# A change to a kernel

A Trainium2 kernel in Tile. Each change is traced through the code before it is run; then its result is given, and at the end why.

## The inputs

From the reference program:

~~~python
D_MODEL = 1024
BATCH = 1
SEQ = 1024
DEPTH = 2
DEC_BATCH = 1
DEC_SEQ = 256
PAST_LEN = 128
GRID_W = 64
HEAD_DIM = 64
N_Q_HEADS = 8
N_KV_HEADS = 2
Q_PER_KV = N_Q_HEADS // N_KV_HEADS
Q_WIDTH = N_Q_HEADS * HEAD_DIM
KV_WIDTH = N_KV_HEADS * HEAD_DIM
SG_GROUPS = 8
SG_GROUP_DIM = 64
SG_WIDTH = SG_GROUPS * SG_GROUP_DIM
CHUNK = 128
Q_BLOCK = 128
D_FF = 2048
CONV_W = 3
ROPE_THETA = 10000.0
EPS = 1e-6
IN_WIDTH = Q_WIDTH + 2 * KV_WIDTH + 2 * SG_WIDTH + 2 * D_MODEL
kernel_name = "hybrid_gqa_gmlp_convffn_encoder"
_drawn_inputs = setup_inputs
def setup_inputs(seed: int = 0) -> dict:
    key = jax.random.key(seed)
    ks = jax.random.split(key, 20)
    f32 = jnp.float32
    def nrm(k, shape, fan_in):
        return jax.random.normal(k, shape, f32) * (fan_in ** -0.5)
    def gain(k, shape):
        return 1.0 + 0.02 * jax.random.normal(k, shape, f32)
    return {
        "x_prompt": jax.random.normal(ks[0], (BATCH, SEQ, D_MODEL), f32),
        "x_sample": jax.random.normal(ks[1], (DEC_BATCH, DEC_SEQ, D_MODEL), f32),
        "attn_norm_g": gain(ks[2], (DEPTH, D_MODEL)),
        "w_in": nrm(ks[3], (DEPTH, D_MODEL, IN_WIDTH), D_MODEL),
        "q_norm_g": gain(ks[4], (DEPTH, HEAD_DIM)),
        "k_norm_g": gain(ks[5], (DEPTH, HEAD_DIM)),
        "sg_norm_g": gain(ks[6], (DEPTH, SG_WIDTH)),
        "sg_w": nrm(ks[7], (DEPTH, SG_GROUPS, CHUNK, CHUNK), CHUNK),
        "sg_b": gain(ks[8], (DEPTH, SG_GROUPS, CHUNK)),
        "w_branch_a": nrm(ks[9], (DEPTH, Q_WIDTH, D_MODEL), Q_WIDTH),
        "w_branch_b": nrm(ks[10], (DEPTH, SG_WIDTH, D_MODEL), SG_WIDTH),
        "w_mix_out": nrm(ks[11], (DEPTH, D_MODEL, D_MODEL), D_MODEL),
        "ffn_norm_g": gain(ks[12], (DEPTH, D_MODEL)),
        "w_up": nrm(ks[13], (DEPTH, D_MODEL, 2 * D_FF), D_MODEL),
        "conv_w": nrm(ks[14], (DEPTH, CONV_W, 2 * D_FF), CONV_W),
        "conv_b": 0.02 * jax.random.normal(ks[15], (DEPTH, 2 * D_FF), f32),
        "w_down": nrm(ks[16], (DEPTH, D_FF, D_MODEL), D_FF),
        "final_norm_g": gain(ks[17], (D_MODEL,)),
    }
def setup_inputs(seed=0):
    import zlib
    import numpy as np
    out = dict(_drawn_inputs(seed))
    spreads = {}
    factors = {'attn_norm_g': 2.934,
     'q_norm_g': 8.0,
     'k_norm_g': 8.0,
     'sg_norm_g': 5.447,
     'sg_b': 5.84,
     'ffn_norm_g': 2.788,
     'conv_b': 2.707,
     'final_norm_g': 2.871}
    for name, (base, spread) in spreads.items():
        noise = np.random.default_rng([zlib.crc32(name.encode()), seed]).standard_normal(out[name].shape)
        drawn = base * np.exp(spread * noise) if base else spread * noise
        out[name] = __import__('jax').numpy.asarray(drawn.astype(out[name].dtype))
    for name, factor in factors.items():
        out[name] = (out[name] * factor).astype(out[name].dtype)
    return out
~~~

## The kernel

This version passes the check below. Parts that the changes do not touch are left out, as marked.

~~~python
import math
from contextlib import ExitStack
import numpy as np
import concourse.bass as bass
import concourse.tile as tile
from concourse import mybir
from concourse._compat import with_exitstack
from concourse.masks import make_identity
F32 = mybir.dt.float32
F32R = mybir.dt.float32r
AF = mybir.ActivationFunctionType
ALU = mybir.AluOpType
AX = mybir.AxisListType
P = 128
D = 1024
S_P, S_S = 1024, 256
NT = S_P + S_S
# ... lines 18 to 25 left out
GO = (0, 512, 1024)
GN = (512, 512, 256)
# ... lines 28 to 35 left out
class FM:
    def __init__(self, alloc, nk, dt, name):
        self.nk, self.dt, self.name, self.alloc = nk, dt, name, alloc
        self.slots = [None, None, None]
    def per(self, g):
        return min(self.nk, 2 if g < 2 else 4)
    def make(self, g):
        if self.slots[g] is None:
            per = self.per(g)
            self.slots[g] = [
                self.alloc([P, per, GN[g]], self.dt, f"{self.name}_{g}_{i}")
# ... lines 47 to 49 left out
    def slot(self, g, i):
        return self.slots[g][i]
# ... lines 52 to 65 left out
class SOp:
    def __init__(self, alloc, np, name):
        self.alloc, self.np, self.name = alloc, np, name
        self.a, self.b, self.c, self.d = ([None] * np for _ in range(4))
        self.s = None
    def pair(self, x, i):
        t = getattr(self, x)
        t[i] = [self.alloc([P, 2, 512], F32R, f"{self.name}{x}{j}{i}") for j in "hl"]
        return t[i]
    def b22(self, i):
        self.d[i] = self.alloc([P, 2, 512], F32R, f"{self.name}d{i}")
        return self.d[i]
    def sample(self):
        n = self.np // 2
        self.s = [[self.alloc([P, 4, 256], F32R, f"{self.name}s{j}{i}") for i in range(n)] for j in "hl"]
        return self.s
# ... lines 82 to 91 left out
def encoder_trunk(ctx, tc, xT, wts, sgw, sgb, cvec, qkg, rope, yT):
# ... lines 93 to 96 left out
    tpool = ctx.enter_context(tc.tile_pool(name="tpool", bufs=5))
# ... lines 98 to 100 left out
    def psum_layout(doubles):
        while psum:
            psum.pop().release()
        if doubles is None:
            return
        for n, bufs in (("p2", doubles), ("p1", 8 - 2 * doubles)):
            if bufs:
                psum.append(
# ... lines 109 to 114 left out
        return tpool.tile(shape, dt, name=name, tag="t")
    def two():
        return psum[0].tile([P, S_P], F32, name="two", tag="two")
# ... lines 118 to 138 left out
    class Weights:
# ... lines 140 to 146 left out
        def fetch(self, upto):
            while self.nst < min(upto, DEPTH * TILES_PER_LAYER):
                for _ in self.fetch_parts(1):
                    pass
        def fetch_parts(self, parts):
# ... lines 152 to 156 left out
            for j in range(parts):
                c = slice(j * n, (j + 1) * n)
                nc.sync.dma_start(out=t[:, c], in_=wts[i][:, c])
                yield
        def presum(self, eng=None):
# ... lines 162 to 165 left out
            eng = eng or nc.gpsimd
            ta, tb = self.st[r], self.st[r + 1]
            a11, a21, a12, a22 = ta[:, :512], ta[:, 512:], tb[:, :512], tb[:, 512:]
            eng.tensor_tensor(out=a22, in0=a21, in1=a22, op=ALU.add)
            eng.tensor_tensor(out=a21, in0=a11, in1=a21, op=ALU.subtract)
            eng.tensor_tensor(out=a11, in0=a22, in1=a11, op=ALU.subtract)
            eng.tensor_tensor(out=a12, in0=a12, in1=a11, op=ALU.subtract)
        def split(self, engs, parts=1):
            i = self.nsp
            kind, r = plan[i]
            src = r + (kind in "bd")
            self.fetch(src + 1)
            if kind == "c":
                self.presum()
            st = self.st[src]
            if kind in "pcd":
                self.st.pop(src)
# ... lines 183 to 187 left out
            for j in range(parts):
                c = slice(j * n, (j + 1) * n)
                nc.scalar.copy(out=hi[:, c], in_=st[:, c])
                engs[i % len(engs)].tensor_tensor(
                    out=lo[:, c], in0=st[:, c], in1=hi[:, c].bitcast(F32), op=ALU.subtract
# ... lines 193 to 195 left out
                yield
        def ensure(self, upto, engs=None):
            while self.nsp < min(upto, len(plan)):
                for _ in self.split(engs or (nc.gpsimd,)):
                    pass
        def __getitem__(self, i):
            return self.hl[i]
    W = Weights()
    both = (nc.vector, nc.gpsimd)
    def wk(i, j, n):
        hi, lo = W[i]
# ... lines 207 to 213 left out
    def split_lo(out, in_, hi, eng):
        eng.tensor_tensor(out=out, in0=in_, in1=hi.bitcast(F32), op=ALU.subtract)
    def rsqrt_small(dst, src, n):
        nc.gpsimd.tensor_tensor(out=dst, in0=src, in1=nhalf[:, :n], op=ALU.pow)
    deferred = []
    def pop_deferred():
        if deferred:
            deferred.pop(0)()
    def flush_deferred():
        while deferred:
            deferred.pop(0)()
    rstd_t = cpool.tile([P, 16], F32, name="rstd_t")
    class Norm:
# ... lines 227 to 230 left out
        def parts(self, g, k):
# ... lines 232 to 236 left out
            nc.vector.scalar_tensor_tensor(
                out=self.hlo.ch(g, k), in0=xs, scalar=gk, in1=hi.bitcast(F32),
                op0=ALU.mult, op1=ALU.subtract,
            )
        def squares(self, g, i, eng=None, later=False):
            n = GN[g]
            eng = eng or nc.gpsimd
            sq = talloc([P, 2, n], F32, f"sq{i}")
            if g < 2:
                src = self.x.slot(g, i)
            else:
                src = self.x.slot(2, i // 2)[:, 2 * (i % 2) : 2 * (i % 2) + 2, :]
            nc.scalar.activation(out=sq, in_=src, func=AF.Square)
            if i == 0:
                self.acc[g] = sq
            def add():
                acc = self.acc[g]
                if i > 0:
                    eng.tensor_tensor(out=acc, in0=acc, in1=sq, op=ALU.add)
                if i == 3:
                    eng.tensor_tensor(out=acc[:, 0], in0=acc[:, 0], in1=acc[:, 1], op=ALU.add)
# ... lines 258 to 260 left out
        def pair(self, g, i):
            if self.hhi is not None:
                self.parts(g, 2 * i)
                self.parts(g, 2 * i + 1)
            self.squares(g, i)
        def stat(self, g):
            n = GN[g]
            nt = n // P
            acc = self.acc.pop(g)
# ... lines 270 to 282 left out
        def spread(self, g):
# ... lines 284 to 287 left out
            nc.vector.tensor_tensor(
                out=r2[:, 1, :nt], in0=r, in1=r2[:, 0, :nt].bitcast(F32), op=ALU.subtract
# ... lines 290 to 296 left out
        def bcast(self, g):
            n = GN[g]
            ps = one()[:, :n]
            d = self.diag.pop(g)
# ... lines 301 to 308 left out
        def finish(self, g, y):
            n, per = GN[g], self.x.per(g)
            rb = self.rb[:, GO[g] : GO[g] + n]
            def step(k):
# ... lines 313 to 321 left out
                nc.sync.dma_start(
                    out=y[k * P : (k + 2) * P, GO[g] : GO[g] + n].rearrange("(c p) n -> p c n", p=P),
                    in_=self.x.slot(g, k // per)[:, o : o + 2],
# ... lines 325 to 336 left out
    def times(out, ps, in1):
        return [
            lambda: nc.vector.tensor_tensor(out=out[:, :S_P], in0=ps[0], in1=in1[:, :S_P], op=ALU.mult),
            lambda: nc.vector.tensor_tensor(
                out=out[:, S_P:], in0=ps[1][:, :S_S], in1=in1[:, S_P:], op=ALU.mult
            ),
        ]
    def run(fs):
        for f in fs:
            f()
    def token_rows(ps, t, wi, per, n):
        for k in range(8):
            token_k(ps, t, k, wi, per, n)
            yield k
# ... lines 351 to 355 left out
    def move_x(src, dst, xx, g, load, only=None):
        per = xx.per(g)
        for i in range(8 // per) if only is None else (only,):
            d = (src if load else dst)[i * per * P : (i + 1) * per * P, GO[g] : GO[g] + GN[g]].rearrange(
                "(c p) n -> p c n", p=P
            )
            if load:
                nc.sync.dma_start(out=xx.slot(g, i), in_=d)
            else:
                nc.sync.dma_start(out=d, in_=xx.slot(g, i))
# ... lines 366 to 370 left out
    first_tile = W.fetch_parts(2)
    for k in range(2):
# ... lines 373 to 375 left out
        next(first_tile)
    nc.sync.dma_start(out=cv[:, C_FFN:], in_=cvec[:, C_FFN:])
    for i in range(1, 4):
        move_x(xT, None, x, 0, True, only=i)
        W.fetch(min(i + 1, 3))
    first_split = W.split((nc.vector,), 2)
    for k in range(2):
        norm.parts(0, k)
        next(first_split)
    next(first_split, None)
    for i in range(1, 4):
        norm.parts(0, 2 * i)
        norm.parts(0, 2 * i + 1)
        W.ensure(i + 1, both)
# ... lines 390 to 393 left out
    for l in range(DEPTH):
# ... lines 395 to 406 left out
        W.ensure(wb0 + 4)
        vsn = [salloc([P, 2, 512], F32, f"vsn{t}") for t in range(NTILE // 2)]
        vps = {}
        def vs_mm(t, last=False):
            vps[t] = one()
            for k in token_rows(vps[t], t, wb0, 2, 512):
                if last and k % 2 == 1:
                    W.ensure(wb0 + 4 + k // 2 + 1, both)
        def vs_post(t):
            dst = vsn[t // 2][:, t % 2]
            nc.scalar.activation(
                out=dst, in_=vps.pop(t), func=AF.Gelu_apprx_tanh, scale=rstd_t[:, t : t + 1]
# ... lines 419 to 429 left out
        if l == 0:
# ... lines 431 to 437 left out
            for i in range(4):
                norm.pair(1, i)
# ... lines 440 to 450 left out
            for i in range(4):
                norm.pair(2, i)
# ... lines 453 to 491 left out
        def spatial(c, gu):
# ... lines 493 to 513 left out
            for g in range(3):
                hi = ushi.ch(g, c)
                src = gu[:, GO[g] : GO[g] + GN[g]]
                split_hi(hi, src)
                split_lo(uslo.ch(g, c), src, hi, nc.gpsimd)
        for c in range(4):
            wi = wb0 + 4 + c
            ps = feature_chunk(lambda k: wk(wi, k, P), hhi, hlo, 8)
            run(late)
            late = []
            W.ensure(wi + 4)
            gu = talloc([P, NT], F32, "gu")
            run(times(gu, ps, norm.rb))
# ... lines 527 to 530 left out
        for c in range(8):
# ... lines 532 to 534 left out
            if c % 2 == 0:
                W.ensure(gbi + 4)
            sg = talloc([P, NT], F32, "sgb")
            run(times(sg, ps, norm.rb))
            nc.scalar.activation(out=sg, in_=sg, func=AF.Sigmoid)
            ps = feature_chunk(lambda k: wk(wbi, (c % 2) * 4 + k, P), ushi, uslo, 4)
            if c % 2 == 1:
                W.ensure(gbi + 4)
            run(times(sg, ps, sg))
            d = dpool.tile([P, NT], F32, name=f"tbd{l}_{c}")
            nc.sync.dma_start(out=d, in_=sg)
            tb_d.append(d)
        ushi = uslo = None
        rA, rB = [], []
        for i in range(2):
# ... lines 550 to 558 left out
            rA.append(r[:, 0])
            rB.append(r[:, 1])
        base = wb0 + 20
        for c in range(8):
            ps = feature_chunk(lambda k: wk(base + c, k, P), hhi, hlo, 8)
            W.ensure(base + c + 4)
            sg = talloc([P, NT], F32, "sga")
            run(times(sg, ps, norm.rb))
            nc.scalar.activation(out=sg, in_=sg, func=AF.Sigmoid)
            d = dpool.tile([P, NT], F32, name=f"gad{l}_{c}")
            nc.sync.dma_start(out=d, in_=sg)
            ga_d.append(d)
        def rope1(src, nh, i, t, tmp):
            n = nh * HD
            pos = t if t < 8 else t - 8
            sq, t1 = tmp[:, 0:n], tmp[:, n : 2 * n]
            nc.scalar.activation(out=sq, in_=src, func=AF.Square, scale=rstd_t[:, t : t + 1])
            ss = smpool.tile([P, 8], F32, name="qss", tag="qss")
            r = smpool.tile([P, 8], F32, name="qr", tag="qr")
            t3 = t1.rearrange("p (h d) -> p h d", d=HD)
            rx = rstd_t[:, t : t + 1]
            nc.vector.tensor_tensor(
                out=t3, in0=src.rearrange("p (h d) -> p h d", d=HD),
# ... lines 582 to 593 left out
            s4 = src.rearrange("p (h f b d) -> p h f b d", f=2, b=2, d=16)
# ... lines 595 to 601 left out
            return (t1, sq), r[:, :nh]
        def rope2(ts, r, nh):
            t1, sq = ts
            nc.gpsimd.tensor_tensor(out=t1, in0=t1, in1=sq, op=ALU.add)
            t3 = t1.rearrange("p (h d) -> p h d", d=HD)
# ... lines 607 to 616 left out
        def first_queries(a, b):
            a.ps, b.ps = one(), one()
            for h in range(2):
                for job in (a, b):
                    for k in range(4 * h, 4 * h + 4):
                        token_k(job.ps, job.t, k, qi, 2, 512)
                    if h == 1 or job is b:
                        yield
        class QTile:
            def __init__(self, t):
                self.t = t
            def mm(self):
                self.ps = one()
                for _ in token_rows(self.ps, self.t, qi, 2, 512):
                    yield
# ... lines 632 to 636 left out
            def tr(self):
# ... lines 638 to 648 left out
                for j in range(2):
                    nc.vector.tensor_tensor(
                        out=q[halves[1 - j], :, j], in0=pst[halves[j]],
                        in1=q[halves[j], :, j].bitcast(F32), op=ALU.subtract,
                    )
                qT[self.t] = q.rearrange("p i j n -> p (i j) n")
        class KVTile:
            def __init__(self, t):
                self.t = t
            def mm(self):
                self.ps = one()
                for _ in token_rows(self.ps[:, :256], self.t, kvi, 4, 256):
                    pass
            def s1(self):
# ... lines 663 to 677 left out
                nc.vector.scalar_tensor_tensor(
                    out=dst[:, :, HD:P], in0=v3, scalar=rx, in1=dst[:, :, 0:HD].bitcast(F32),
                    op0=ALU.mult, op1=ALU.subtract,
# ... lines 681 to 683 left out
            def tr(self):
# ... lines 685 to 693 left out
                for h in range(2):
                    for j in range(2):
                        nc.vector.tensor_tensor(
                            out=k[h][j][halves[1 - j]], in0=pst[halves[h]],
                            in1=k[h][h][halves[h]].bitcast(F32), op=ALU.subtract,
                        )
        ohi, olo = FM(salloc, 4, F32R, "oh"), FM(salloc, 4, F32R, "ol")
        class Unit:
# ... lines 702 to 722 left out
            def expo(self, a):
# ... lines 724 to 729 left out
                s = smpool.tile([P, 1], F32, name="sm", tag="sm")
# ... lines 731 to 742 left out
            def transposes(self, a):
# ... lines 744 to 747 left out
                elif self.pT is None:
                    self.pT = []
                    for b in range(0, nb, 4):
                        n = min(4, nb)
                        self.pT.append(
                            [salloc([P, n, 256], F32R, "pTh"), salloc([P, n, 256], F32R, "pTl")]
                        )
                for b in range(0, nb, 4):
# ... lines 756 to 764 left out
                    nc.vector.tensor_tensor(
                        out=lo, in0=ps[:, :n], in1=hi.bitcast(F32), op=ALU.subtract
# ... lines 767 to 791 left out
            def out3(self):
# ... lines 793 to 798 left out
                nc.gpsimd.tensor_tensor(
                    out=olo.tok(self.t, self.hp), in0=ot[:, 1], in1=hi.bitcast(F32), op=ALU.subtract
# ... lines 801 to 830 left out
        W.ensure(qi + 2)
# ... lines 832 to 840 left out
        W.ensure(qi + 4, both)
        mm = first_queries(jobs[n], jobs[n + 1])
        next(mm)
        jobs[n - 2].tr()
        jobs[n - 1].s2()
        next(mm)
        jobs[n].s1()
        next(mm)
# ... lines 849 to 853 left out
        def do(c, i):
            nonlocal step
            if c == "m":
                if i not in mms:
                    mms[i] = jobs[i].mm()
                next(mms[i])
            elif c in "tu":
                jobs[i - 2].tr()
            elif c == "v":
                jobs[i - 1].tr()
            elif c in "23":
                jobs[i - 1].s2()
            elif c == "1":
                jobs[i].s1()
            elif i >= n + 3:
# ... lines 869 to 878 left out
        for n in range(step, nh):
            attention_step(n)
            if 24 <= n < 40:
                if n % 4 == 0:
                    prep = W.split((nc.gpsimd,), 4)
                next(prep)
# ... lines 885 to 905 left out
        def operand(n, name):
            out = []
            for g in range(2):
                out.append(FMR([salloc([P, 2, 512], F32R, f"{name}h{g}") for _ in range(n // 2)],
                               [salloc([P, 2, 512], F32R, f"{name}l{g}") for _ in range(n // 2)]))
            s2 = [salloc([P, 2, 2, 256], F32R, f"{name}2") for _ in range(n // 2)]
            out.append(FMR([a[:, 0] for a in s2], [a[:, 1] for a in s2]))
            return out
        def put(op, k, buf):
            for g in range(3):
                src = buf[:, GO[g] : GO[g] + GN[g]]
                split_hi(op[g].hi(k), src)
                split_lo(op[g].lo(k), src, op[g].hi(k), nc.gpsimd)
        def merge(c, tile_i, op, k, later, mid=None):
# ... lines 920 to 924 left out
            a, b = gates.pop(c)
# ... lines 926 to 929 left out
            fs = times(a, ps, a) + [
# ... lines 931 to 933 left out
            if later:
                deferred.extend(fs)
            else:
                run(fs)
# ... lines 938 to 946 left out
        def round_mid(op, tile_i, xx):
            wblock = lambda oc, k: wk(tile_i + oc // 4, (oc % 4) * 2 + k, P)
            for oc in range(8):
                for g in range(3):
                    accumulate(op, g, oc, wblock, xx)
                if oc % 4 == 3:
                    W.ensure(tile_i + oc // 4 + 4)
            flush_deferred()
        def round_last(op, tile_i, xx, nm, final=False, hook=None, order=None):
# ... lines 956 to 958 left out
            W.ensure(tile_i + n)
            order = order or ((0, 1, 2) if final else GORDER)
            eng = nc.vector if final else nc.gpsimd
            add = None
            for gi, g in enumerate(order):
                p = order[gi - 1] if gi else None
                for oc in range(8):
# ... lines 966 to 969 left out
                    if hook is not None:
                        hook(gi, g, oc)
                        continue
                    if final and gi and oc == 2:
                        nm.stat(p)
                        nm.spread(p)
                    if final and gi and oc == 3 + gi:
                        nm.bcast(p)
                        deferred.extend(nm.finish(p, yT))
                    if not final and gi == 1 and oc == 4:
                        nm.stat(p)
                    if oc % 2 == 1:
                        if nm.hhi is not None:
                            nm.parts(g, oc - 1)
                            nm.parts(g, oc)
                        if final:
                            add = nm.squares(g, oc // 2, eng, True)
                        elif gi > 0:
                            nm.squares(g, oc // 2, eng)
                    if not final and gi == 0 and oc == 7:
                        for i in range(4):
                            nm.squares(g, i, eng)
                    if not final and gi == 2 and oc == 1:
                        nm.spread(order[0])
                    if gi == 2 and oc % per == per - 1:
                        W.ensure(tile_i + 4 + oc // per + 1, (nc.vector,))
            if final:
                add()
                pop_deferred()
                nm.stat(2)
                flush_deferred()
                nm.spread(2)
                nm.bcast(2)
                run(nm.finish(2, yT))
            flush_deferred()
        load_gates(0)
        for g in range(3):
            x.make(g)
            move_x(xs_dram, None, x, g, True)
        wi = wb0 + 34
        m0 = operand(2, "m0")
        merge(0, wi, m0, 0, False, mid=last_pv)
        load_gates(1)
        units = heads = None
        merge(1, wi, m0, 1, False)
        W.ensure(wi + 4)
        m1 = operand(2, "m1")
        merge(2, wi + 1, m1, 0, False)
        merge(3, wi + 1, m1, 1, True)
        W.ensure(wi + 5)
        round_mid(m0, wi + 2, x)
        m0 = None
        m2 = operand(4, "m2")
        for c in range(4, 8):
            merge(c, wi + 4 + (c - 4) // 2, m2, c - 4, c == 7)
            if c % 2 == 1:
                W.ensure(wi + 8 + (c - 4) // 2)
        round_mid(m1, wi + 6, x)
        kG = vG = qT = m1 = None
        norm = Norm(x, C_FFN + 8 * l, None, None)
        hop = SOp(salloc, 4, "h")
        xs2 = dpool.tile([D, NT], F32, name="xmid")
        def hnorm(g, k):
            xk = x.ch(g, k)
            nc.vector.scalar_tensor_tensor(
                out=xk, in0=xk, scalar=cv[:, norm.gcol + k : norm.gcol + k + 1],
                in1=norm.rb[:, GO[g] : GO[g] + GN[g]], op0=ALU.mult, op1=ALU.mult,
            )
        def split2(t, src, eng):
            split_hi(t[0], src)
            split_lo(t[1], src, t[0], eng)
        def h_sample(i):
            for k in range(4 * i, 4 * i + 4):
                hnorm(2, k)
            if i == 0:
                hop.sample()
            split2((hop.s[0][i], hop.s[1][i]), x.slot(2, i), nc.gpsimd)
# ... lines 1047 to 1066 stand in the diff
            i = oc // 2
            if oc % 2 == 1 and not (g == 2 and oc % 4 == 1):
                move_x(None, xs2, x, g, False, only=i if g < 2 else oc // 4)
            if oc % 2 == 1:
                norm.squares(g, i, nc.gpsimd if gi == 2 and oc < 4 else nc.vector)
            if gi == 0:
                if oc % 2 == 1:
                    W.ensure(wi + 13 + i)
            elif gi == 1:
                if oc == 2:
                    norm.stat(1)
                elif oc == 3:
                    norm.spread(1)
                    W.presum()
                elif oc == 5:
                    norm.bcast(1)
                    W.ensure(wi + 17)
                elif oc > 5:
                    h_pair(1, oc - 6)
            else:
                if oc == 0:
                    norm.stat(2)
                    h_pair(1, 2)
                elif oc == 1:
                    norm.spread(2)
                    h_pair(1, 3)
                elif oc == 2:
                    norm.bcast(2)
                    h_sample(0)
                elif oc == 3:
                    h_sample(1)
                elif oc < 6:
                    for q in (2 * oc - 8, 2 * oc - 7):
                        b22(x.slot(1, q), q, hop, nc.gpsimd)
                    if oc == 5:
                        W.ensure(wi + 18)
        W.ahead = 4
        round_last(m2, wi + 8, x, norm, hook=h_hook, order=(1, 2, 0))
        wi += 12
        m2 = ohi = olo = None
        class Product:
            def __init__(self, v, b0, op):
                self.v, self.b0, self.op = v, b0, op
                self.x = self.y = self.z = self.s = None
            def w(self, what, i):
                t, half = LEFT[what]
                hi, lo = W[self.v[t]]
                o = half * 512 + (self.b0 + i) * P
                return hi[:, o : o + P], lo[:, o : o + P]
            def mm(self, out, left, right, more=False):
                for i in range(self.op.np):
                    whi, wlo = self.w(left, i)
                    bhi, blo = self.op.get(right, i)
                    mm3(out, whi, wlo, bhi, blo, not more and i == 0, i == self.op.np - 1, more)
            def first(self):
                self.x, self.y = one(), one()
                for i in range(self.op.np):
                    for out, left, right in ((self.x, "A11", "B11"), (self.y, "A12", "B21")):
                        mm3(out, *self.w(left, i), *self.op.get(right, i), i == 0, i == self.op.np - 1)
            def direct_steps(self):
                self.s = one()
                n = 2 * self.op.np
                for m, ws in enumerate((("A11", "A12"), ("A21", "A22"))):
                    out = self.s[:, 256 * m : 256 * m + 256]
                    for k in range(n):
                        mm3(out, *self.w(ws[k % 2], k // 2), *self.op.smp(k), k == 0, k == n - 1)
                        if k % (n // 2) == n // 2 - 1:
                            yield
            def direct(self):
                for _ in self.direct_steps():
                    pass
            def p6(self):
                self.mm(self.x, "S2", "T2", True)
            def p5(self):
                self.z = one()
                self.mm(self.z, "S1", "T1")
            def p7(self):
                self.mm(self.x, "S3", "T3", True)
            def p4(self):
                self.mm(self.y, "A22", "T4")
            def p3(self):
                self.mm(self.z, "S4", "B22", True)
        final = l == DEPTH - 1
        actd = dpool.tile([DFF, NT], F32, name="actd")
        class Up:
            def __init__(self, j, v):
                self.j, self.p = j, Product(v, 0, hop)
                self.raw = [None, None]
                self.raw_s = None
                self.dst = [None, None]
                self.tap = [None, None]
            def alloc_raw(self, m):
                if self.raw[m] is None:
                    if self.j == 0:
                        t = talloc([P, NT], F32, "raw")
                        self.raw[m] = t[:, :S_P]
                    else:
                        self.raw[m] = salloc([P, S_P], F32, "raw")
                return self.raw[m]
            def part(self, m, half):
                return self.alloc_raw(m)[:, 512 * half : 512 * half + 512]
            def snap(self, m, half):
                nc.scalar.copy(out=self.part(m, half), in_=self.p.x)
            def add(self, m, half, ps, src=None):
                o = self.part(m, half)
                nc.vector.tensor_tensor(out=o, in0=o if src is None else src, in1=ps, op=ALU.add)
            def sample(self):
                if self.raw_s is None:
                    self.raw_s = salloc([P, 2, S_S], F32, "raw_s")
                nc.scalar.copy(out=self.raw_s, in_=self.p.s.rearrange("p (m n) -> p m n", n=S_S))
            def c22(self):
                self.snap(1, 0)
                self.add(1, 1, self.p.z, self.part(1, 0))
            def c21(self):
                self.add(1, 0, self.p.y)
            def c12(self):
                self.add(0, 1, self.p.z)
            def conv(self, m):
                c = self.j + 16 * m
                c0 = C_CW + l * 96 + c
                w0, w1, w2 = (cv[:, c0 + 32 * i : c0 + 32 * i + 1] for i in range(3))
                bias = cv[:, C_CB + l * 32 + c : C_CB + l * 32 + c + 1]
                d = self.dst[m] = talloc([P, NT], F32, "conv")
                r, rs = self.raw[m], self.raw_s[:, m]
                nc.scalar.activation(out=d[:, :S_P], in_=r, func=AF.Identity, scale=w1, bias=bias)
# ... lines 1192 to 1198 stand in the diff
                        nc.vector.scalar_tensor_tensor(
# ... lines 1200 to 1206 stand in the diff
                g, v = self.dst
                nc.vector.tensor_tensor(out=v, in0=v, in1=g, op=ALU.mult)
                nc.sync.dma_start(out=actd[self.j * P : (self.j + 1) * P], in_=v)
                self.dst = self.raw_s = None
        class Round:
            def __init__(self, r, alloc):
                self.r, self.alloc = r, alloc
                self.op = SOp(salloc, 2, f"a{r}")
            def load(self):
                rows = slice(4 * self.r * P, (4 * self.r + 4) * P)
                self.e = [self.alloc([P, 2, 512], F32, "ae") for _ in range(2)]
                self.o = [self.alloc([P, 2, 512], F32, "ao") for _ in range(2)]
                self.sm = salloc([P, 4, S_S], F32, "as")
                for i in range(2):
                    for t, o in ((self.e[i], 0), (self.o[i], 512)):
# ... lines 1222 to 1254 stand in the diff
                def step(h, i):
                    t = [salloc([P, 2, 512], F32R, f"{n}{j}{h}{i}") for j in "hl"]
# ... lines 1257 to 1263 stand in the diff
        psum_layout(0)
        def group_tiles(j):
            return [v0 + i for i in ((0, 1, 4, 5), (2, 3, 6, 7))[j]] if j < 2 else [v0 + 4 * j + i for i in range(4)]
        ups = [Up(j, group_tiles(j)) for j in range(2)]
        d0, d1 = (u.p.direct_steps() for u in ups)
        next(d0)
        next(d0)
        norm.stat(0)
        next(d0)
        next(d0)
        norm.spread(0)
        next(d1)
        norm.bcast(0)
        for _ in d1:
            pass
        los = []
        for i in range(4):
            h_pair(0, i)
            run(los)
            los = split_both(hop.pair("a", i), x.slot(0, i))
        run(los)
        for u in ups:
            u.p.first()
        los = []
        for i in range(4):
# ... lines 1289 to 1299 stand in the diff
                split_hi(h[:, j], e[:, j])
                split_lo(lo[:, j], e[:, j], h[:, j], eng)
        for u in ups:
            u.sample()
        ups[1].snap(0, 0)
        W.presum(nc.vector)
        W.ensure(v0 + 7)
        x = None
        for u in ups:
            u.add(0, 0, u.p.y)
        prev = None
        rounds = [Round(r, salloc if r == 0 else talloc) for r in range(4)]
        for j in range(16):
            v = v0 + 4 * j
            if j < 2:
                u = ups[j]
            else:
                u = Up(j, group_tiles(j))
                u.p.first()
                u.p.direct()
# ... lines 1320 to 1325 stand in the diff
                if j > 1:
                    u.snap(0, 0)
                    W.ensure(v + 4)
                prev.taps(0)
                prev.gelu()
                if j > 1:
                    u.add(0, 0, u.p.y)
                prev.taps(1)
                prev.act()
                if j > 1:
                    u.sample()
# ... lines 1337 to 1351 stand in the diff
            u.p.p3()
            u.c12()
            prev = u
        x = FM(salloc, 8, F32, "xd")
# ... lines 1356 to 1376 stand in the diff
            rd = rounds[r]
            nx = rounds[r + 1]
            for q in range(2):
                ps = [Product(range(wi, wi + 4), 2 * m, rd.op) for m in range(2)]
                for m, p in enumerate(ps):
                    k = 4 * q + 2 * m
                    p.first()
                    p.direct()
                    add_x(0, k, p.x)
                    add_x(0, k, p.y)
                    add_x(2, k, p.s[:, :256])
# ... lines 1388 to 1421 stand in the diff
            norm = Norm(x, C_ATT + 8 * (l + 1), hhi, hlo)
        else:
            hhi = hlo = None
            norm = Norm(x, C_FIN, None, None)
        rounds = rd = nx = None
        round_last(last, wi, x, norm, final)
        psum_layout(None if final else 2)
        last = None
def _pack_weights(w_in, wa, wb, wm, wu, wd):
    w_in = w_in.reshape(8, P, -1)
    out = []
    def cols(w, c0, n, ks):
        return w[ks, :, c0 : c0 + n].transpose(1, 0, 2).reshape(P, -1)
    def kblock(w, c0):
        return cols(w, c0, P, slice(0, 8))
    for i in range(4):
        out.append(cols(w_in, CVS, 512, slice(2 * i, 2 * i + 2)))
    for c in range(4):
        out.append(kblock(w_in, CU + c * P))
    def branch(w, c):
        w4 = w.reshape(4, P, D)
        return np.concatenate([cols(w4, (c + j) * P, P, slice(0, 4)) for j in range(2)], axis=1)
    for c in range(0, 8, 2):
        out.append(kblock(w_in, CGB + c * P))
        out.append(branch(wb, c))
        out.append(kblock(w_in, CGB + (c + 1) * P))
    for c in range(8):
        out.append(kblock(w_in, CGA + c * P))
    for i in range(2):
        out.append(cols(w_in, CK, 256, slice(4 * i, 4 * i + 4)))
    for i in range(4):
        out.append(cols(w_in, CQ, 512, slice(2 * i, 2 * i + 2)))
    def rnd(w, r):
        wr = w.reshape(-1, P, D)[2 * r : 2 * r + 2]
        a = wr.reshape(2, P, 8, P).transpose(1, 2, 0, 3)
        return [a[:, :4].reshape(P, 1024), a[:, 4:].reshape(P, 1024)]
    out.append(branch(wa, 0))
    out.append(branch(wa, 2))
    out.extend(rnd(wm, 0))
    out.append(branch(wa, 4))
    out.append(branch(wa, 6))
    out.extend(rnd(wm, 1))
    def last4(w):
        w = w.transpose(1, 2, 0, 3)
        return [w[:, 2 * i : 2 * i + 2].reshape(P, 1024) for i in range(4)]
    out.extend(last4(wm.reshape(8, P, 8, P)[4:]))
    def group(w, ks, ms):
        for par in range(2):
            blocks = [
                w[k[par], :, m[j] * P : (m[j] + 1) * P] for j in range(2) for m in ms for k in ks
            ]
            out.append(np.concatenate(blocks, axis=1))
    wu = wu.reshape(8, P, -1)
    for j in range(16):
        group(wu, [(2 * i, 2 * i + 1) for i in range(4)], [(j, 16 + j)])
    wd3 = wd.reshape(16, P, D)
    for r in range(3):
        for q in range(2):
            ks = [(4 * r + 2 * i, 4 * r + 2 * i + 1) for i in range(2)]
            group(wd3, ks, [(4 * q + 2 * m, 4 * q + 2 * m + 1) for m in range(2)])
    out.extend(last4(wd.reshape(16, P, 8, P)[12:]))
    return np.stack(out)
def _rope_tables():
    half = HD // 2
    t = np.arange(S_P)
    freq = np.float32(10000.0) ** (-np.arange(0, half, 2).astype(np.float32) / np.float32(half))
    freq = freq.astype(np.float32)
    ar = (t // GRID_W).astype(np.float32)[:, None] * freq[None, :]
    ac = (t % GRID_W).astype(np.float32)[:, None] * freq[None, :]
    cos = np.concatenate([np.cos(ar), np.cos(ar), np.cos(ac), np.cos(ac)], axis=1)
    sin = np.concatenate([-np.sin(ar), np.sin(ar), -np.sin(ac), np.sin(ac)], axis=1)
    tab = np.stack([cos, sin]).astype(np.float32).reshape(2, 8, P, HD)
    return np.ascontiguousarray(tab.transpose(2, 0, 1, 3))
def _layout(i):
    f = {k: np.asarray(v) for k, v in i.items()}
    a = {}
    a["xT"] = np.ascontiguousarray(np.concatenate([f["x_prompt"][0], f["x_sample"][0]], axis=0).T)
# ... lines 1499 to 1528 left out
def kernel(**inputs):
# ... lines 1530 to 1537 left out
    for name in _INS:
        arr = lay[name]
        arrays[f"in_{name}_dram"] = arr
        args.append(
            nc.dram_tensor(f"in_{name}_dram", arr.shape, mybir.dt.from_np(arr.dtype), kind="ExternalInput").ap()
        )
    args.append(nc.dram_tensor("out_0_dram", (D, NT), F32, kind="ExternalOutput").ap())
# ... lines 1545 to 1548 left out
    return (
        np.ascontiguousarray(y[:S_P])[None],
        np.ascontiguousarray(y[S_P:])[None],
    )
~~~

## The check

Each version is built for the chip and then run in the instruction-level simulator with its race detector on. The run must end, and the outputs must be finite and agree with the reference within bounds. A version can fail by a data race, a semaphore race, a deadlock, NaN or inf, wrong values, a read of memory that it has not written, or a refusal by the build. The simulator fills memory that was never written with NaN and refuses most reads of bytes that still belong to an earlier tile. Tile gives a tile its slot at its first write; tiles of one tag take their slots in the order in which the code first writes them, while other ready work may be reordered; a deadlock over slots is found when the kernel is built.

## Change 1, to the kernel above

~~~diff
--- before.py
+++ after.py
@@ -1047,20 +1047,24 @@
         def h_pair(g, i):
             for k in (2 * i, 2 * i + 1):
                 hnorm(g, k)
-        def split_both(t, src):
+        def split_both(t, src, dve=0):
             split_hi(t[0], src)
             return [
                 lambda j=j, e=e: split_lo(t[1][:, j], src[:, j], t[0][:, j], e)
-                for j, e in ((0, nc.vector), (1, nc.gpsimd))
+                for j, e in ((dve, nc.vector), (1 - dve, nc.gpsimd))
             ]
         def b22(o, i, op, eng):
             d = op.b22(i)
             split_hi(d[:, 0], o[:, 1])
             split_lo(d[:, 1], o[:, 1], d[:, 0], eng)
-        def sums_first(e, o, eng):
-            eng.tensor_tensor(out=e[:, 0], in0=o[:, 0], in1=e[:, 0], op=ALU.subtract)
-            eng.tensor_tensor(out=o[:, 0], in0=o[:, 1], in1=o[:, 0], op=ALU.subtract)
-            eng.tensor_tensor(out=o[:, 1], in0=o[:, 1], in1=e[:, 0], op=ALU.subtract)
+        def sums_first(e, o, eng, steps=False):
+            todo = [
+                lambda out=out, a=a, b=b: eng.tensor_tensor(out=out, in0=a, in1=b, op=ALU.subtract)
+                for out, a, b in (
+                    (e[:, 0], o[:, 0], e[:, 0]), (o[:, 0], o[:, 1], o[:, 0]), (o[:, 1], o[:, 1], e[:, 0])
+                )
+            ]
+            return todo if steps else run(todo)
         def sum_t4(e, o, eng):
             eng.tensor_tensor(out=e[:, 1], in0=e[:, 1], in1=o[:, 1], op=ALU.subtract)
         def h_hook(gi, g, oc):
@@ -1192,7 +1196,11 @@
                 nc.scalar.activation(out=d[:, S_P:], in_=rs, func=AF.Identity, scale=w1, bias=bias)
                 self.tap[m] = (w0, w2)
             def taps(self, m):
+                for _ in self.tap_steps(m):
+                    pass
+            def tap_steps(self, m):
                 d, r, rs = self.dst[m], self.raw[m], self.raw_s[:, m]
+                self.raw[m] = None
                 for src, o, n in ((r, 0, S_P), (rs, S_P, S_S)):
                     for shift, w in ((-1, self.tap[m][0]), (1, self.tap[m][1])):
                         a, b = (1, n) if shift < 0 else (0, n - 1)
@@ -1200,7 +1208,8 @@
                             out=d[:, o + a : o + b], in0=src[:, a + shift : b + shift], scalar=w,
                             in1=d[:, o + a : o + b], op0=ALU.mult, op1=ALU.add,
                         )
-                self.raw[m] = None
+                        if n == S_P:
+                            yield
             def gelu(self):
                 nc.scalar.activation(out=self.dst[0], in_=self.dst[0], func=AF.Gelu_apprx_tanh)
             def act(self):
@@ -1222,33 +1231,27 @@
                         rr = slice((4 * self.r + 2 * i) * P, (4 * self.r + 2 * i + 2) * P)
                         nc.sync.dma_start(out=t, in_=actd[rr, o : o + 512].rearrange("(c p) n -> p c n", p=P))
                 nc.sync.dma_start(out=self.sm, in_=actd[rows, S_P:].rearrange("(c p) n -> p c n", p=P))
-            def sample(self):
+            def sample(self, eng):
                 s = self.op.sample()
-                split2((s[0][0], s[1][0]), self.sm, nc.gpsimd)
+                split2((s[0][0], s[1][0]), self.sm, eng)
                 self.sm = None
-            def pairs(self, x, src):
+            def pairs(self, x):
                 los = []
                 for i in range(2):
-                    los += split_both(self.op.pair(x, i), src[i])
+                    los += split_both(self.op.pair(x, i), (self.o if x == "c" else self.e)[i], 1 if x == "c" else 0)
                 run(los)
+            def early(self):
+                self.pairs("a")
+                self.sample(nc.vector)
+                for i in range(2):
+                    b22(self.o[i], i, self.op, nc.vector)
             def sums(self):
+                out = []
                 for i in range(2):
-                    b22(self.o[i], i, self.op, nc.gpsimd)
-                for i in range(2):
-                    sums_first(self.e[i], self.o[i], nc.vector)
-                    sum_t4(self.e[i], self.o[i], nc.vector)
-            def early(self):
-                self.pairs("a", self.e)
-                self.sample()
-            def b(self):
-                self.pairs("b", self.e)
-            def c(self):
-                self.pairs("c", self.o)
-            def steps(self, direct):
-                if direct:
-                    return [self.load] + [None] * 5 + self.direct_steps()
-                return [self.load, None, lambda: self.pairs("a", self.e), self.sample, self.sums] + [None] * 8 + [
-                    self.b, self.c]
+                    e, o = self.e[i], self.o[i]
+                    out += sums_first(e, o, nc.vector, True)
+                    out.append(lambda e=e, o=o: sum_t4(e, o, nc.vector))
+                return out
             def direct_steps(self):
                 n = f"a{self.r}"
                 g = [[[None] * 2, [None] * 2] for _ in range(2)]
@@ -1257,7 +1260,7 @@
                     g[h][0][i], g[h][1][i] = t
                     run(split_both(t, (self.e, self.o)[h][i]))
                 def smp():
-                    self.sample()
+                    self.sample(nc.gpsimd)
                     self.plain = [FMR(*g[0]), FMR(*g[1]), FMR(self.op.s[0], self.op.s[1], 4)]
                 return [smp] + [lambda h=h, i=i: step(h, i) for h in range(2) for i in range(2)]
         v0 = wi
@@ -1289,11 +1292,14 @@
             sums_first(x.slot(0, i), x.slot(1, i), nc.vector)
             sum_t4(x.slot(0, i), x.slot(1, i), nc.gpsimd)
             run(los)
-            los = split_both(hop.pair("c", i), x.slot(1, i))[::-1]
-            if i == 2:
+            los = split_both(hop.pair("c", i), x.slot(1, i), 1)
+            if i == 1:
                 ups[0].snap(0, 0)
         run(los)
+        ups[0].p.p6()
         for i in range(4):
+            if i == 2:
+                ups[0].snap(0, 1)
             e = x.slot(0, i)
             h, lo = hop.pair("b", i)
             for j, eng in ((0, nc.vector), (1, nc.gpsimd)):
@@ -1320,6 +1326,9 @@
             if j == 1:
                 u.p.p6()
                 u.snap(0, 1)
+                u.p.p5()
+                u.p.p7()
+                u.c22()
             if j > 0:
                 prev.conv(0)
                 prev.conv(1)
@@ -1337,15 +1346,16 @@
                 W.ensure(v + 5)
             if j == 15:
                 rounds[0].load()
-            if j != 1:
+            if j > 1:
                 u.p.p6()
                 u.snap(0, 1)
-            u.p.p5()
-            u.p.p7()
-            u.c22()
+            if j != 1:
+                u.p.p5()
+                u.p.p7()
+                u.c22()
+            W.ensure(v + (8 if j == 0 else 6))
             if j == 15:
                 rounds[0].early()
-            W.ensure(v + (8 if j == 0 else 6))
             W.presum()
             u.p.p4()
             u.c21()
@@ -1356,21 +1366,19 @@
         for g in (0, 2, 1):
             x.make(g)
             move_x(xs2, None, x, g, True)
-        rounds[0].sums()
-        rounds[0].c()
-        rounds[0].b()
+        run(rounds[0].sums())
+        rounds[0].pairs("c")
+        rounds[0].pairs("b")
         hop = None
         def add_x(g, k, ps):
             dst = x.ch(g, k)
             nc.vector.tensor_tensor(out=dst, in0=dst, in1=ps, op=ALU.add)
         wi = v0 + 64
         last = None
-        todo = [
-            lambda: (prev.conv(0), prev.conv(1)), lambda: prev.taps(0), prev.gelu, lambda: prev.taps(1), prev.act,
-        ]
-        def pop_todo():
-            if todo:
-                f = todo.pop(0)
+        todo = []
+        def pop(fs):
+            if fs:
+                f = fs.pop(0)
                 if f is not None:
                     f()
         for r in range(3):
@@ -1388,34 +1396,53 @@
                     add_x(2, k + 1, p.s[:, 256:])
                     if m == 0:
                         W.ensure(wi + 4)
-                        if r or q:
-                            pop_todo()
+                    if r == 0 and q == 1:
+                        if m == 0:
+                            prev.act()
+                            nx.load()
+                        else:
+                            nx.early()
                 W.ensure(wi + 5)
-                if q == 0:
-                    todo += nx.steps(r == 2)
+                if r == 0 and q == 0:
+                    t0, t1 = prev.tap_steps(0), prev.tap_steps(1)
+                    todo += [lambda: prev.conv(0), lambda: next(t0), lambda: next(t0), lambda: next(t0, None),
+                             lambda: (prev.gelu(), prev.conv(1)), lambda: next(t1), lambda: next(t1),
+                             lambda: next(t1, None)]
+                elif q == 0 and r < 2:
+                    nx.load()
+                    todo += [None, None, lambda: nx.pairs("a"), None, lambda: nx.sample(nc.gpsimd), None,
+                             lambda: b22(nx.o[0], 0, nx.op, nc.vector), lambda: b22(nx.o[1], 1, nx.op, nc.vector)]
+                elif r < 2:
+                    todo += nx.sums()
+                elif q:
+                    nx.load()
+                    todo += [None] * 4 + nx.direct_steps()
                 for m, p in enumerate(ps):
                     k = 4 * q + 2 * m
                     p.p6()
                     add_x(1, k, p.x)
-                    pop_todo()
+                    pop(todo)
                     p.p5()
                     p.p7()
                     add_x(1, k + 1, p.x)
                     add_x(1, k + 1, p.z)
-                    pop_todo()
+                    pop(todo)
                     if m == 1:
                         W.ensure(wi + 6)
                         W.presum()
                     p.p4()
                     add_x(0, k + 1, p.x)
                     add_x(0, k + 1, p.y)
-                    pop_todo()
+                    pop(todo)
                     p.p3()
                     add_x(1, k, p.z)
-                    pop_todo()
+                    pop(todo)
                 wi += 4
             while todo:
-                pop_todo()
+                pop(todo)
+            if r < 2:
+                nx.pairs("c")
+                nx.pairs("b")
         last = nx.plain
         if not final:
             hhi, hlo = FM(salloc, 8, F32R, "hhn"), FM(salloc, 8, F32R, "hln")
~~~

### Trace

1. Hunks in order.
 - `split_both` gains `dve`, choosing which half the Vector engine splits. `sums_first` can return its three subtractions as a list.
 - `taps` becomes a wrapper over the generator `tap_steps`; `self.raw[m] = None` moves to its start.
 - `Round`: `sample(eng)`, `pairs(x)`; `early` now holds a, sample and b22; `sums` returns a list; `b`, `c`, `steps` go.
 - Before the j loop: snap at i == 1, `ups[0].p.p6()` after the c pairs, snap(0, 1) at i == 2.
 - j loop: for j == 1, p5, p7, c22 move ahead of `prev.conv`; `W.ensure` moves ahead of `early`.
 - Round loop: new `todo` lists, `pop`, explicit `nx.load`, `nx.early`, and c and b pairs at the end.

2. `sums_first` arithmetic. In order: `e0 = o0 - e0`, `o0 = o1 - o0`, `o1 = o1 - e0`, then `sum_t4` gives `e1 = e1 - o1`. The new lambdas bind `out=out, a=a, b=b`, and `sums` binds `e=e, o=o`, so late binding does not send both loops to i = 1. Each is a subtraction of fp32 SBUF views starting at one partition. The results are those of the old order.

3. Originals consumed before being overwritten? `early` runs `self.pairs("a")` on e, `self.sample`, and `b22` on `o[:, 1]`. For round 0 that runs at j == 15, and `run(rounds[0].sums())` only after the loop. For round 1, `nx.early()` is issued at r 0, q 1, m 1, before `todo += nx.sums()` in the same q. For round 2, the eight q 0 entries end with the two `b22` calls and sums joins at q 1. All three keep the copy before the overwrite.

4. `tap_steps` trips. The first `next` issues shift -1 on the prompt and yields (`n == S_P`), the second issues shift +1 and yields, the third issues both sample taps and ends, which `next(t0, None)` absorbs. The body is lazy: `t0 = prev.tap_steps(0)` does not read `self.dst[0]` until after the popped `prev.conv(0)`. `t1` likewise starts after `prev.conv(1)`. Dropping `self.raw[m]` early leaves local `r` holding it until the generator ends, so the buffer is not lost between steps. `taps` exhausts the generator too.

5. Pop counts. Each m pops four times (after the p6, p7, p4 and p3 groups), so each q pops eight. At r 0, q 0 the list has 1+3+1+3 = 8 entries, all issued before q 1. Therefore `prev.act()` at q 1, m 0 has gelu and all taps ahead of it. At r 0, q 1 there are 2 × 4 = 8 sums. At r 1, q 0 there are 8 entries, three of them None, and q 1 has 8 sums. At r 2, q 0 appends nothing; q 1 has 4 + 5 = 9, and `while todo: pop(todo)` takes the last before `last = nx.plain`.

6. Can tag "t", with five buffers, lock? At r 0 two conv tiles are written first. Then `act` reads them, and only afterwards does `nx.load()` write four tiles. The old code held the same sequence. Round 2's four come at r 1, q 0, after round 1's `nx.pairs("c")` and `nx.pairs("b")` at the end of r 0, its last readers. Round 3's come at r 2, q 1, after round 2's last readers at the end of r 1. Every tile a load may wait on has its readers written earlier in the code, so no cycle over slots forms.

7. DRAM. Round 1 loads `actd` rows of j 4..7, round 3 rows of j 12..15; j = 15's store is `prev.act()` in r 0, ahead of the r 2 load. Tile tracks that write and read.

8. Early p6 for `ups[0]`: are S2 and T2 there? `presum` leaves `a11` as S2 in the post-sum tile. `group_tiles(0)` is v0+0, 1, 4, 5. In the hook, `W.presum()` at gi 1, oc 3 and `W.ensure(wi + 17)`, with v0 = wi + 12, split indices through v0+4; `wi + 18` reaches v0+5. T2 is `o[:, 1]`, in the c pair, whose last low halves are issued by `run(los)` immediately before p6. `LEFT` and `SOp.get` are left out; the S2 position rests on the presum layout.

9. PSUM order of that bank. `ups[0].snap(0, 0)` copies `p.x` at i == 1, after `first()`; p6 then adds with `more`, and snap(0, 1) at i == 2 follows it. The j == 0 branch no longer repeats p6 because of `if j > 1`. p7 still adds after the second snap. `first()` has ended its group with stop before the snap, a synchronised read between accumulation steps is allowed on the hardware, as the Trainium skill states of PSUM, and Tile supplies the waits.

10. j == 1. p5 needs S1 of group 1, index v0+7; j == 0's `W.ensure(v + 8)` covers it. p6 and p7 need v0+6, covered by `W.ensure(v0 + 7)`. `u.add(0, 0, u.p.y)` has already read y before p4 restarts it, and c22 reads z before p3 adds. The z tiles of j 0 and 1 are still taken before j 2's x and y, so the eight-bank order does not change.

11. Space. At j 1, one 4 KiB raw tile is now live beside the previous `raw_s` (2 KiB). At j 15, the two d tiles (8 KiB) come before x (40 KiB) is made rather than after, with no larger set later. The `salloc` body and the total are left out, so no sum can be formed; the final live set with c and b is the old one. The c and b pairs at r 1 come later than before, and at r 0 they were already drained at the end.

12. Engine legality and names. `b22` and the round sample on the Vector engine work on SBUF, with the F32R high half written by ScalarE before it is subtracted. GpSimd touches no PSUM in the new lines. `self.sm` is set by `load` before each `sample`, and removed names `steps`, `b`, `c`, `pop_todo` have no remaining printed caller. Could in-order engines cross at the early p6? PE waits on splits issued earlier, and ACT waits on p6 only at its later snap, so the chain runs forward.

13. Weighing. No fault follows from the printed lines. The riskiest new access is the early p6 on S2 and T2, closed by `W.ensure(wi + 17)` and `run(los)`; next is the slot order of the loads, closed by `prev.act()` preceding `nx.load()`. What remains open is unprinted allocator space. The forecast is a pass.

Verdict before the run: it passes the check (chance of passing: 83 in 100).

### Result

The version passed the check.

## Why change 1 passed

A near version deadlocked:

~~~text
DeadlockException: Deadlock detected!
Tile conv_11768 (needed by I-11769, InstActivation from kernel.py::1195) is waiting for a slot of tag 't' of pool 'tpool' (bufs=5); all of that tag's slots are held by ae_11550, ae_11551, ao_11552, ao_11553, conv_11717.
If the tiles on a line above must be live at the same time, raise bufs= for their tag or give some of them another tag.
  line 1561, in kernel: with _tile.TileContext(nc) as tc:
~~~

From that version to this one (the hunks that bear on the fault; 2 others are left out):

~~~diff
--- before.py
+++ after.py
@@ -1393,16 +1398,22 @@
                         W.ensure(wi + 4)
                     if r == 0 and q == 1:
-                        prev.conv(m)
-                        prev.taps(m)
-                        (prev.act if m else prev.gelu)()
+                        if m == 0:
+                            prev.act()
+                            nx.load()
+                        else:
+                            nx.early()
                 W.ensure(wi + 5)
-                if q == 0:
-                    if r < 2:
-                        nx.load()
-                        todo += [None, None, lambda: nx.pairs("a"), None, lambda: nx.sample(nc.gpsimd), None,
-                                 lambda: b22(nx.o[0], 0, nx.op, nc.vector), lambda: b22(nx.o[1], 1, nx.op, nc.vector)]
+                if r == 0 and q == 0:
+                    t0, t1 = prev.tap_steps(0), prev.tap_steps(1)
+                    todo += [lambda: prev.conv(0), lambda: next(t0), lambda: next(t0), lambda: next(t0, None),
+                             lambda: (prev.gelu(), prev.conv(1)), lambda: next(t1), lambda: next(t1),
+                             lambda: next(t1, None)]
+                elif q == 0 and r < 2:
+                    nx.load()
+                    todo += [None, None, lambda: nx.pairs("a"), None, lambda: nx.sample(nc.gpsimd), None,
+                             lambda: b22(nx.o[0], 0, nx.op, nc.vector), lambda: b22(nx.o[1], 1, nx.op, nc.vector)]
                 elif r < 2:
                     todo += nx.sums()
-                else:
+                elif q:
                     nx.load()
                     todo += [None] * 4 + nx.direct_steps()
~~~

The tag "t" has five slots (`bufs=5`), while a `load` for rounds 1 to 3 takes four and j = 15's conv pair takes two. At r 0 the six cannot be live together. This version pops `prev.conv(0)`, the taps, `prev.gelu()`, `prev.conv(1)` and its taps during q 0. It then writes `prev.act()` and only afterwards `nx.load()`. The load may wait on conv tiles, but their last readers are earlier in the code, so slots come free.

The near version put `nx.load()` in r 0, q 0 and the convs in q 1. The message lists the holders: `ae_11550`, `ae_11551`, `ao_11552`, `ao_11553` and `conv_11717`, five of five, while `conv_11768` waits, likely the second `prev.conv(m)`. `conv_11717` is freed only after `prev.act`, which needs the second conv. The ae and ao tiles have last readers in `nx.pairs("c")` and `nx.pairs("b")`, written at the end of r 0. So each holder needs work written after the waiting conv.

The deciding rule: a tile waiting for a slot must find some holder whose last readers depend neither on the waiting write nor, where the engines' order is fixed, on work queued behind it. The later loads keep it, since each follows the previous round's `pairs("c")` and `pairs("b")`.

On a chip. No chip run of this version is shown, and a pass in the simulator leaves that open.

The trace in hindsight. The forecast was right. Step 6 decided it: five buffers, two conv tiles written and read by `act`, then four load tiles, each load preceded by the previous round's last readers. Step 5 supports it with 1+3+1+3 = 8 entries against eight pops in q 0, so `act` has every tap ahead of it. Step 5 has one miscount: the r 1, q 0 list holds four None entries, not three; its total of eight stands and nothing else rests on the slip. Step 8 rested on `LEFT`, `SOp.get` and the plan, as does the placing of S1 to S3 in step 10, and step 11 on the `salloc` body, all left out. The pass settles the early p6 operands and the early p5 and p7, in the simulator only; the space left open in step 11 was settled when the kernel was built.

To carry over. When a change moves loads and computed tiles that share a pool tag, count the slots in code order and check that every tile that must wait finds some holder whose last reader is already written, or at least needs neither the waiting tile nor, where the engines' order is fixed, any work queued behind its first write.
